# A change to a kernel

A Trainium2 kernel in raw Bass. Each change is traced through the code before it is run; then its result is given, and at the end why.

## The inputs

From the reference program:

~~~python
D_MODEL = 1024
BATCH = 1
SEQ = 512
DEPTH = 1
DEC_BATCH = 8
DEC_SEQ = 1
PAST_LEN = 256
PAGE_SIZE = 128
HEAD_DIM = 64
H_FOX = 8
H_NSA = 8
H_KV = 2
GQA_GROUP = H_NSA // H_KV
W_FOX = H_FOX * HEAD_DIM
W_NSA = H_NSA * HEAD_DIM
W_KV = H_KV * HEAD_DIM
D_FF = 2816
CMP_STRIDE = 16
CMP_LEN = 32
CMP_RATIO = CMP_LEN // CMP_STRIDE
CMP_HIDDEN = HEAD_DIM
SLC_LEN = 64
SLC_TOPN = 16
WINDOW = 512
ROPE_THETA = 10000.0
Q_BLOCK = 128
EPS = 1e-6
NEG = -1e30
FORCE_SCORE = 1e4
N_PAGES = PAST_LEN // PAGE_SIZE
N_POOL = (5 * DEC_BATCH * N_PAGES + 3) // 4
WIN_BUF = min(WINDOW, PAST_LEN)
IN_SPLITS = (W_FOX, W_FOX, W_FOX, H_FOX, W_NSA, 6 * W_KV, 3 * H_NSA)
IN_COLS = W_FOX * 3 + H_FOX + W_NSA + 6 * W_KV + 3 * H_NSA
kernel_name = 'hymba_fox_nsa_macaron_decode_step'
~~~

The reference program's inputs, by name, type and shape:

~~~text
x_prompt: float32 [1, 512, 1024]
x_sample: float32 [8, 1, 1024]
cache_fox_kv: float32 [1, 20, 128, 2, 8, 64]
cache_fox_logf: float32 [1, 20, 128, 8]
cache_nsa_kv: float32 [1, 20, 128, 4, 2, 64]
state_nsa_win_kv: float32 [1, 8, 256, 2, 2, 64]
page_table: int32 [8, 2]
g_ffn1_pre: float32 [1, 1024]
w_ffn1_gate: float32 [1, 1024, 2816]
w_ffn1_up: float32 [1, 1024, 2816]
w_ffn1_down: float32 [1, 2816, 1024]
g_ffn1_post: float32 [1, 1024]
g_mix_pre: float32 [1, 1024]
w_in: float32 [1, 1024, 2848]
b_fox_f: float32 [1, 8]
w_cmpk_1: float32 [1, 2048, 64]
w_cmpk_2: float32 [1, 64, 64]
pe_cmpk: float32 [1, 32, 64]
w_cmpv_1: float32 [1, 2048, 64]
w_cmpv_2: float32 [1, 64, 64]
pe_cmpv: float32 [1, 32, 64]
g_fox_out: float32 [1, 512]
g_nsa_out: float32 [1, 512]
w_out: float32 [1, 1024, 1024]
g_mix_post: float32 [1, 1024]
g_ffn2_pre: float32 [1, 1024]
w_ffn2_gate: float32 [1, 1024, 2816]
w_ffn2_up: float32 [1, 1024, 2816]
w_ffn2_down: float32 [1, 2816, 1024]
g_ffn2_post: float32 [1, 1024]
~~~

## The kernel

This version passes the check below. Parts that the changes do not touch are left out, as marked.

~~~python
from contextlib import ExitStack
import numpy as np
import concourse.bass as bass
from concourse import mybir
F32 = mybir.dt.float32
F32R = mybir.dt.float32r
BF16 = mybir.dt.bfloat16
I32 = mybir.dt.int32
ALU = mybir.AluOpType
ACT = mybir.ActivationFunctionType
AX = mybir.AxisListType
P = 128
D_MODEL, SEQ, DEC, PAST, PAGE = 1024, 512, 8, 256, 128
TOK = SEQ + DEC
HALF = TOK // 2
DH, HF, HN, HKV = 64, 8, 8, 2
D_FF = 2816
CMP_STRIDE, CMP_LEN = 16, 32
THETA, EPS, NEG = 10000.0, 1e-6, -1e30
KT = D_MODEL // P
# ... lines 21 to 24 left out
NPG = PAST // PAGE
NPAGE = DEC * NPG
N_POOL = (5 * NPAGE + 3) // 4
NEWK = PAST + 1
N_CMP = (SEQ - CMP_LEN) // CMP_STRIDE + 1
N_CMP_S = (PAST - CMP_LEN) // CMP_STRIDE + 1
XLEN = SEQ + DEC * PAST + CMP_LEN
# ... lines 32 to 37 stand in the diff
NPROJ = len(TILES)
ROPED = ("nq", "cmpk", "slck", "wink")
AUXED = ROPED + ("fg", "fv", "slcv", "winv")
STACKED = ("fq", "nq", "fk", "slck", "wink")
STORED = {5 + n: ("fox", n) for n in range(8)}
STORED.update({17: ("nsa", 0), 20: ("nsa", 1), 18: ("nsa", 2), 21: ("nsa", 3), 19: ("win", 0), 22: ("win", 1)})
# ... lines 44 to 46 left out
GAINS = ["ffn1_pre", "ffn1_post", "mix_pre", "out", "mix_post", "ffn2_pre", "ffn2_post"]
FFN_ITEMS = 2 * FT + 2 * 2 * KT
IT_PROJ = FFN_ITEMS
IT_OUT = IT_PROJ + NPROJ
IT_F2 = IT_OUT + KT
N_ITEMS = IT_F2 + FFN_ITEMS
FFN_STEPS = FFN_ITEMS // 2
def const_columns():
    at, out = 0, {}
# ... lines 56 to 67 left out
def transfers():
    out, k = [], 0
    for f in (1, 2):
        part = []
# ... lines 72 to 82 left out
def unit(v):
    if v < 4 * HF:
        return True, v // 4, 0, v % 4, v // 4
    w = v - 4 * HF
    return False, w // 8, (w // 4) % 2, w % 4, HF + w // 4
# ... lines 88 to 91 left out
        self.kind, self.g, self.size, before, gates = phase
# ... lines 93 to 107 left out
def layer_kernel(nc, I, O):
    with ExitStack() as ctx:
        made = {}
        def sem(name):
            if name not in made:
                made[name] = ctx.enter_context(nc.semaphore(name))
            return made[name]
# ... lines 115 to 126 left out
        class Region:
            def __init__(self, start, size):
                self.at, self.end = start, start + size
            def put(self, name, shape, dt):
                here = self.at
                size = int(np.prod(shape[1:])) * (2 if dt == BF16 else 4)
                self.at += -(-size // 32) * 32
                assert self.at <= self.end, (name, self.at, self.end)
                return nc.alloc_sbuf_tensor_at(name, shape, dt, offset=here)
        cc, ncol = const_columns()
        kept = cc["causal"][0]
        tile_b = TOK * 4
# ... lines 139 to 146 left out
        row_max = fixed.put("row_max", [P, 96], F32)
# ... lines 148 to 150 left out
        fk_new = fixed.put("fk_new", [P, 4, DEC], F32)
        nk_new = fixed.put("nk_new", [P, 2, DEC], F32)
        fq_new = fixed.put("fq_new", [P, 4, DEC], F32)
        nq_new = fixed.put("nq_new", [P, 4, DEC], F32)
        fg_new = fixed.put("fg_new", [P, DEC], F32)
        pages = fixed.put("pages", [1, NPAGE], I32)
        dense = Region(fixed.end, 3 * KT * tile_b + 8 * 4096)
        H = dense.put("H", [P, KT, TOK], F32)
        xh0 = dense.at
# ... lines 160 to 165 stand in the diff
        a0, asize = dense.end, base + room - dense.end
        ffn = Region(a0, asize)
# ... lines 168 to 176 left out
        att = Region(a0, asize)
        OT = att.put("OT", [P, 8, TOK], F32)
# ... lines 179 to 181 left out
        KST = att.put("KST", [P, 8, SEQ], F32R)
        v0 = att.at
        VT = att.put("VT", [P, QT, 512], F32)
        p0 = att.at
        PTS = att.put("PTS", [P, 2, QT, SEQ], F32)
        t0 = att.at
        TR = att.put("TR", [P, 4, TOK], F32)
        r0 = att.at
# ... lines 190 to 195 stand in the diff
        RS = rope.put("RS", [P, TOK], F32)
        fgr = Region(p0, 16384)
        LF = [fgr.put(f"LF{i}", [P, TOK], F32) for i in range(5)]
        cum_hi = fgr.put("cum_hi", [P, SEQ], BF16)
# ... lines 200 to 207 stand in the diff
        PC = cs.put("PC", [P, QT, HN, 32], F32)
        PCT = cs.put("PCT", [P, 2, SEQ], F32)
        cv = Region(v0, 8192)
        kc_new = cv.put("kc_new", [P, P], F32)
# ... lines 212 to 229 stand in the diff
        KW = dk.put("KW", [P, DEC, NEWK], F32)
        PZ[1] = dk.put("PZS", [P, NPG, DEC * ROWS], F32)
        OS = dk.put("OS", [ROWS, 2, DH], F32)
        dp = Region(p0, 16384)
        KD = dp.put("KD", [P, DEC, KCMP], F32)
        PZ[0] = dp.put("PZF", [P, NPG, DEC * ROWS], F32)
        LFS = dp.put("LFS", [ROWS, NEWK], F32)
# ... lines 237 to 258 left out
        ps = ctx.enter_context(nc.psum_tensor("ps", [P, 8, 512], F32))
# ... lines 260 to 275 left out
        def view(ap, start, dims):
            return bass.AP(ap.tensor, ap.offset + start, [list(ap.ap[0])] + dims)
# ... lines 278 to 292 left out
        w_hi, w_lo = sem("w_hi"), sem("w_lo")
        used = sem("items_used")
# ... lines 295 to 297 left out
        def splitter(eng, part):
            def write(k, par, slot, count, j, width):
                if not isinstance(k, int) or k >= 2:
                    eng.wait_ge(used, k - 1)
                if part == "hi":
                    eng.wait_ge(w_raw[slot], count)
                    nc.scalar.copy(WH[:, par, 0:width], RAW[:, slot, j, 0:width]).then_inc(w_hi, 1)
                else:
                    eng.wait_ge(w_hi, k + 1)
                    nc.vector.tensor_tensor(WL[:, par, 0:width], RAW[:, slot, j, 0:width],
                                            WH[:, par, 0:width], ALU.subtract).then_inc(w_lo, 1)
# ... lines 309 to 320 left out
        def stored_sem(j):
            name, n = STORED[j]
            if name == "nsa" and n < 2:
                return f"nsa{n}_stored"
            return f"r_stored{of_kind(j, ROPED) % 2}" if TILES[j] in ROPED else f"t_stored{j % 4}"
# ... lines 326 to 331 stand in the diff
            if run >= 2:
                eng.wait_ge(sem("att_pv"), run - 1)
# ... lines 334 to 337 left out
        def _(sp):
# ... lines 339 to 342 left out
            def stream(first, count):
                for d in range(first, first + count):
                    name, idx, k, n = dmas[d]
                    if d >= 2:
                        done = dmas[d - 2][2] + dmas[d - 2][3]
                        sp.wait_ge(w_hi, done)
                        sp.wait_ge(w_lo, done)
                    width = I["w_" + name].shape[-1]
                    sp.dma_start(RAW[:, d % 2, 0:n, 0:width], source(name, idx, n)).then_inc(w_raw[d % 2], 16)
            def stream_ffn(f, skip):
                for phase in ffn_phases():
# ... lines 354 to 359 left out
                    with sp.Fori(0, (size - 4) // 2) as i:
                        for j in (0, 1):
                            d = first + 2 + j
                            sp.wait_ge(w_hi, i * 4 + (k - 2 + 2 * j))
                            sp.wait_ge(w_lo, i * 4 + (k - 2 + 2 * j))
# ... lines 365 to 367 left out
            sp.dma_start(gains[:, :], I["gains"]).then_inc(sem("gains_in"), 16)
            sp.dma_start(H[:, 0:2, :], I["x"][:, 0:2, :]).then_inc(sem("x_in0"), 16)
            stream(0, 1)
            for q in range(1, 4):
                sp.dma_start(H[:, 2 * q:2 * q + 2, :], I["x"][:, 2 * q:2 * q + 2, :]).then_inc(
                    sem(f"x_in{q}"), 16)
            sp.dma_start(C[:, :], I["consts"][:, 0:kept]).then_inc(sem("consts_in"), 16)
            stream(1, 1)
            sp.dma_start(pages[:, :], I["pages"]).then_inc(sem("pages_in"), 16)
            sp.dma_start(O["win_old"], I["win_old"]).then_inc(sem("old_stored"), 16)
            stream_ffn(0, True)
            n_in = (NPROJ + 1) // 2
            mid = FFN_STEPS
# ... lines 381 to 436 stand in the diff
            sp.wait_ge(sem("old_stored"), 16)
        @block.scalar
        def _(act):
            split, split_behind = splitter(act, "hi")
# ... lines 441 to 448 left out
            def rstd(s, kind, factor, dst, done):
                act.wait_ge(sem(kind), since(kind, s, 1))
                e = 1 if factor == 4 else 0
                nc.scalar.activation(two(ST[:, 0, :]), halves(2), ACT.Ln, scale=factor / D_MODEL,
                                     bias=const("eps")[:, e:e + 1]).then_inc(sem(kind + "_ln"), 1)
                act.wait_ge(sem(kind + "_ln"), since(kind + "_ln", s, 1))
                nc.scalar.activation(dst, ST[:, 0, :], ACT.Exp, scale=-0.5).then_inc(sem(done), 1)
# ... lines 456 to 514 left out
            def store(j):
                if j in STORED:
                    name, n = STORED[j]
                    src = RO[:, of_kind(j, ROPED) % 2, :] if TILES[j] in ROPED else TR[:, j % 4, :]
                    act.dma_start(O[name][n], src).then_inc(sem(stored_sem(j)), 16)
# ... lines 520 to 538 left out
            def softplus():
                act.wait_ge(sem("lf_abs"), 1)
                nc.scalar.activation(LF[2][32:40, :], LF[1][32:40, :], ACT.Exp, scale=-1.0).then_inc(
                    sem("lf_exp"), 1)
                act.wait_ge(sem("lf_exp"), 1)
                nc.scalar.activation(LF[3][32:40, :], LF[2][32:40, :], ACT.Ln,
                                     bias=ones[32:40, 0:1]).then_inc(sem("lf_ln"), 1)
            def forget_out():
                act.wait_ge(sem("lf_done"), 1)
                act.dma_start(O["logf"], LF[4][32:40, :]).then_inc(sem("lf_stored"), 16)
                act.wait_ge(sem("new_cleared"), 1)
# ... lines 550 to 556 stand in the diff
                        stacks(j)
                        store(j)
# ... lines 559 to 565 left out
            def pair_out(t):
                act.wait_ge(sem("att_pv"), runs_of_pair(t)[-1] + 1)
                nc.scalar.copy(OT[:, t, 0:SEQ], ps[:, 6 + t % 2, :]).then_inc(sem("att_out"), 1)
            def attention(u0, u1, pairs):
                pairs = list(pairs)
                for v in range(u0, u1 + 3):
                    if v < u1:
                        W = P * (unit(v)[3] + 1)
# ... lines 574 to 580 stand in the diff
                    if w >= u0 and w % 2:
                        turn_out(act, nc.scalar.copy, w, "att_odd_out")
# ... lines 583 to 588 left out
            project(NB1, NPROJ)
            for n in (0, 1):
                act.wait_ge(sem(f"r_stored{n}"), max(stored_count(j) for j in STORED
                                                     if stored_sem(j) == f"r_stored{n}"))
            act.wait_ge(sem("nsa0_stored"), 16)
# ... lines 594 to 602 stand in the diff
                nc.scalar.copy(KCS[64 * kv:64 * kv + 64, kv, 0:32],
                               ps[64 * kv:64 * kv + 64, 0, 0:32]).then_inc(sem("kc_hi"), 1)
# ... lines 605 to 607 left out
            for h in range(HN):
                act.wait_ge(sem("cmp_scored"), h + 1)
# ... lines 610 to 612 left out
            nc.scalar.activation(PC[:, :, :, :], SCM[:, :, :, :], ACT.Exp).then_inc(sem("cmp_exp"), 1)
            for g in (0, 1):
                act.wait_ge(sem("cmp_back"), g + 1)
                nc.scalar.copy(PCT[:, g, :], ps[:, 6 + g, :]).then_inc(sem("cmp_pct"), 1)
            for n, (a, b) in enumerate(((0, NEWK), (0, NEWK), (0, NEWK), (NEWK, KCMP))):
# ... lines 618 to 620 left out
                nc.scalar.activation(dst[:, a:b], src, ACT.Exp, bias=dmax[:, n:n + 1],
                                     accum_out=dsum[:, n:n + 1]).then_inc(sem("d_exp"), 1)
            for n in range(3):
                act.wait_ge(sem("d_turned"), n + 1)
                for g in range(NPG):
                    act.wait_ge(sem(f"pz_cleared{n}"), 1)
                    q = nc.scalar.copy(view(PZ[n][:, g, :], 0, [[ROWS + HF, DEC], [1, HF]]),
# ... lines 628 to 633 stand in the diff
                    dst = OACC[:, g, :] if t == 0 else OSQ[:, t - 1, :]
                    if g == 1 and t > 0:
                        act.wait_ge(sem("oacc"), t)
                    nc.scalar.activation(dst, OT[:, 4 * g + t, :], ACT.Square).then_inc(sem("osq"), 1)
            for g in (0, 1):
                act.wait_ge(sem("oss"), g + 1)
                nc.scalar.activation(two(OR[:, g, :]), halves(2 + g), ACT.Ln, scale=1.0 / 512,
                                     bias=const("eps")[:, 0:1]).then_inc(sem("oss_ln"), 1)
                act.wait_ge(sem("oss_ln"), g + 1)
                nc.scalar.activation(OR[:, g, :], OR[:, g, :], ACT.Exp, scale=-0.5).then_inc(sem("orstd"), 1)
            for t in range(8):
                act.wait_ge(sem("onormed"), t + 1)
                nc.scalar.activation(XH[:, t, :], OT[:, t, :], ACT.Copy, scale=gain("out", t)).then_inc(
# ... lines 647 to 654 left out
            for t in range(KT):
                act.wait_ge(sem("mixed"), since("mixed", "c", t + 1))
                act.dma_start(O["y"][:, t, :], H[:, t, :]).then_inc(sem("y_stored"), 16)
        @block.vector
        def _(dve):
            split, split_behind = splitter(dve, "lo")
# ... lines 661 to 691 left out
            def ffn(f, s):
                def body(st):
                    k = st.M * 2 + IT_F[f]
                    if st.kind == "gu":
                        dve.wait_ge(used, k + 1)
# ... lines 697 to 699 left out
                        dve.wait_ge(used, k + 2)
# ... lines 701 to 711 left out
                    dve.wait_ge(used, k + 2)
# ... lines 713 to 727 left out
            def rope_part(j):
# ... lines 729 to 737 left out
                for i in before:
                    dve.wait_ge(sem(stored_sem(i)), stored_count(i))
                nc.vector.tensor_tensor(RO[:, r % 2, :], RC[:, :], RS[:, :], ALU.add).then_inc(sem("roped"), 1)
            def stacks(j):
# ... lines 742 to 749 left out
                for h in range(2):
                    part = slice(64 * h, 64 * h + 64)
# ... lines 752 to 761 left out
            def forget_arguments():
                r = slice(32, 32 + HF)
                bias = gains[r, KT * len(GAINS):KT * len(GAINS) + 1]
# ... lines 765 to 793 left out
            def project(j0, j1):
                for j in range(j0, j1 + 1):
                    if j < j1:
                        dve.wait_ge(used, IT_PROJ + j + 1)
                        if j >= 4:
                            old = j - 4
                            if old in STORED and TILES[old] not in ROPED:
                                dve.wait_ge(sem(stored_sem(old)), stored_count(old))
# ... lines 802 to 804 left out
                                dve.wait_ge(sem("turned_out"), 1)
                        nc.vector.tensor_tensor(two(TR[:, j % 4, :]), halves(j % 2), two(R1[:, :]),
# ... lines 807 to 814 stand in the diff
                        if j == 1:
                            forget_arguments()
# ... lines 817 to 824 left out
            def attention(u0, u1):
                for v in range(u0, u1 + 3):
# ... lines 827 to 833 stand in the diff
                        dve.wait_ge(sem("att_exp"), u + 1)
                        nc.vector.reciprocal(row_inv[:, u:u + 1], row_sum[:, u:u + 1]).then_inc(
                            sem("att_inv"), 1)
# ... lines 837 to 842 stand in the diff
            attention(0, 4 * HF)
# ... lines 844 to 853 stand in the diff
                nc.vector.tensor_tensor(KCS[64 - 64 * kv:128 - 64 * kv, kv, 0:32],
                                        ps[64 * kv:64 * kv + 64, 0, 0:32],
                                        KCS[64 * kv:64 * kv + 64, kv, 0:32], ALU.subtract).then_inc(
# ... lines 857 to 859 left out
            for h in range(HN):
# ... lines 861 to 875 left out
            link(nc.vector.reduce_sum(csum[:, :, :], PC[:, :, :, :], AX.X))
            link(nc.vector.reciprocal(csum[:, :, :], csum[:, :, :]))
            link(nc.vector.tensor_tensor(cinv[:, :, :], view(gates[:, :, :], 0, [[24, QT], [3, HN]]),
                                         csum[:, :, :], ALU.mult))
# ... lines 880 to 907 stand in the diff
            link(nc.vector.reduce_sum(picked[:, :], GB[:, :, :], AX.X))
            link(nc.vector.tensor_copy(LFS[:, PAST:NEWK], picked[:, 3:4]))
            dve.wait_ge(sem("lf_in"), 16 * NPAGE)
            link(nc.vector.tensor_tensor_scan(CUMS[:, :], view(ones[0:ROWS, :], 0, [[0, NEWK]]), LFS[:, :],
                                              0.0, ALU.mult, ALU.add))
            dve.wait_ge(sem("kf_scored"), DEC)
            link(nc.vector.tensor_tensor(SC[0][:, :], ps[0:ROWS, 0, 0:NEWK], CUMS[:, :], ALU.subtract))
            nc.vector.reduce_max(dmax[:, 0:1], SC[0][:, :], AX.X, negate=True).then_inc(sem("d_max"), 1)
            for n, bank, a, b in ((1, 2, 0, NEWK), (3, 2, NEWK, KCMP), (2, 3, 0, NEWK)):
                dve.wait_ge(sem("d_scored"), bank - 1)
                nc.vector.reduce_max(dmax[:, n:n + 1], ps[0:ROWS, bank, a:b], AX.X, negate=True).then_inc(
# ... lines 919 to 943 left out
            link(nc.vector.tensor_tensor(EN[:, :, :], view(ps[0:ROWS, 0, :], 0, [[DH, HKV], [1, DH]]),
                                         view(const("is_kv")[0:ROWS, :], 0, [[1, HKV], [0, DH]]), ALU.mult))
            nc.vector.tensor_tensor(OS[:, 1, :], EN[:, 0, :], EN[:, 1, :], ALU.add).then_inc(sem("d_o"), 1)
            for g in (0, 1):
                dve.wait_ge(sem("d_ot"), g + 1)
                for j in (0, 1):
                    q = nc.vector.tensor_copy(
# ... lines 951 to 956 stand in the diff
                    if g + t > 1:
# ... lines 958 to 960 left out
            for t in range(9):
                if t < 8:
                    dve.wait_ge(sem("orstd"), t // 4 + 1)
                    nc.vector.tensor_tensor(OT[:, t, :], OT[:, t, :], OR[:, t // 4, :], ALU.mult).then_inc(
# ... lines 965 to 968 left out
            for t in range(KT):
                dve.wait_ge(used, IT_OUT + t + 1)
# ... lines 971 to 976 left out
        def _(pool):
# ... lines 978 to 1012 left out
            def attention(u0, u1):
                for u in range(u0, u1):
                    fox, h, br, i, _ = unit(u)
                    W = P * (i + 1)
# ... lines 1017 to 1020 left out
                    else:
                        c = 3 * h + 1 + br
                        nc.gpsimd.tensor_scalar(PR[:, u % 4, 0:W], PR[:, u % 4, 0:W], row_inv[:, u:u + 1],
                                                gates[:, i, c:c + 1], ALU.mult, ALU.mult).then_inc(
                            sem("att_scaled"), 1)
            ffn(0, "a")
# ... lines 1027 to 1041 stand in the diff
            for t in range(KT):
                accumulate("b", t, t % 2, t)
# ... lines 1044 to 1047 left out
        def _(pe):
            def ready(k):
                pe.wait_ge(w_hi, k + 1)
                pe.wait_ge(w_lo, k + 1)
            def products(par, n, xh, xl, slot, first=True, last=True, kt0=0, arrived=None):
# ... lines 1053 to 1062 left out
                q.then_inc(used, 1)
# ... lines 1064 to 1134 left out
            def project(j0, j1):
# ... lines 1136 to 1145 left out
                turn(j1 - 1)
            def scores(v):
                fox, h, br, i, _ = unit(v)
# ... lines 1149 to 1157 stand in the diff
                if fox:
                    nc.tensor.matmul(bank[:, 0:W], selb[:, h * P:h * P + P], cumb[:, 0:W],
                                     start=False, stop=False, skip_group_check=True)
                nc.tensor.matmul(bank[:, W - P:W], identb[:, :], causalb[:, :], start=False, stop=True,
                                 skip_group_check=True).then_inc(sem("att_scored"), 1)
            def turn_p(w):
                i = unit(w)[3]
# ... lines 1165 to 1171 left out
            def weigh(run, kb):
                fox, h, br, _, _ = unit(4 * run)
                t, j = (h // 2) + (0 if fox else 4), h % 2
                c = h * DH if fox else br * P + (h // 4) * DH
                if kb == 0:
                    pe.wait_ge(sem("att_even_out"), 2 * run + 2)
                    pe.wait_ge(sem("att_odd_out"), 2 * run + 2)
                    if t >= 2 and j == 0 and br == 0:
                        pe.wait_ge(sem("att_out"), t - 1)
                q = nc.tensor.matmul(ps[64 * j:64 * j + 64, 6 + t % 2, kb * P:SEQ], VT[:, kb, c:c + DH],
                                     PTS[:, run % 2, kb, kb * P:SEQ], start=kb == 0 and br == 0,
# ... lines 1183 to 1188 stand in the diff
                    if v < u1:
                        scores(v)
                    if v - 3 >= u0:
# ... lines 1192 to 1197 stand in the diff
            pe.wait_ge(sem("stack_lo"), of_kind(NB1, STACKED))
            pe.wait_ge(sem("projected"), NB1)
# ... lines 1200 to 1203 left out
            pe.wait_ge(sem("att_out"), 4)
            pe.wait_ge(sem("att_even_out"), 2 * HF)
            project(NB1, NPROJ)
            pe.wait_ge(sem("stack_lo"), of_kind(NPROJ, STACKED))
# ... lines 1208 to 1221 stand in the diff
                             start=True, stop=True).then_inc(sem("cmp_kv"), 1)
            pe.wait_ge(sem("cmp_gelu"), 2)
            nc.tensor.matmul(ps[0:32, 1, 0:P], HID[1][:, 0:32], W2[:, 1, :],
                             start=True, stop=True).then_inc(sem("cmp_kv"), 1)
            nc.tensor.matmul(ps[:, 2, 0:P], HID[1][:, 32:160], W2[:, 1, :],
# ... lines 1227 to 1231 left out
            for h in range(HN):
                if h >= 4:
                    pe.wait_ge(sem("cmp_sct"), h - 3)
                for part in (0, 1):
                    q = nc.tensor.matmul(ps[:, h % 4, :], KCS[:, h // 4, :], QST[:, h, part, :],
                                         start=part == 0, stop=part == 1)
                q.then_inc(sem("cmp_scored"), 1)
            pe.wait_ge(sem("cmp_sct"), HN)
            for i in range(QT):
                for g in (0, 1):
# ... lines 1242 to 1247 stand in the diff
                    q = nc.tensor.transpose(ps[:, 6 + g, i * P:i * P + P],
                                            PC[:, i, 4 * g:4 * g + 4, :].rearrange("p h n -> p (h n)"), ident)
# ... lines 1250 to 1256 stand in the diff
            for c in range(4):
                q = nc.tensor.matmul(ps[0:ROWS, 1, c * DEC:(c + 1) * DEC],
# ... lines 1259 to 1272 stand in the diff
                q = nc.tensor.matmul(ps[0:ROWS, 2, 0:KCMP], QBN[:, b * ROWS:(b + 1) * ROWS], KD[:, b, :],
                                     start=b == 0, stop=b == DEC - 1)
            q.then_inc(sem("d_scored"), 1)
            pe.wait_ge(sem("kw_in"), 16)
            pe.wait_ge(sem("kw_new"), 1)
            for b in range(DEC):
                q = nc.tensor.matmul(ps[0:ROWS, 3, 0:NEWK], QBN[:, b * ROWS:(b + 1) * ROWS], KW[:, b, :],
                                     start=b == 0, stop=b == DEC - 1)
            q.then_inc(sem("d_scored"), 1)
# ... lines 1282 to 1296 left out
            pe.wait_ge(sem("vf_in"), 16 * NPAGE)
# ... lines 1298 to 1303 left out
            pe.wait_ge(sem("vs_in"), 16 * NPAGE)
# ... lines 1305 to 1353 left out
        for part in range(3):
# ... lines 1355 to 1365 left out
def lay_out(x):
# ... lines 1367 to 1377 left out
    bias = np.zeros((P, 1), np.float32)
    bias[32:32 + HF, 0] = get("b_fox_f")[0]
    out["gains"] = np.concatenate(cols + [bias], axis=1)
    for f in (1, 2):
# ... lines 1382 to 1384 left out
        for g, size in enumerate(GROUPS):
            part = items(down[r:r + size * P])
# ... lines 1387 to 1389 left out
    fox = 3 * HF * DH
    nq = fox + HF
    kv = nq + HN * DH
# ... lines 1393 to 1400 left out
    w1, w2 = np.zeros((2, P, CMP_LEN, P), np.float32), np.zeros((P, 2, P), np.float32)
# ... lines 1402 to 1422 left out
OUTPUTS = {"y": (P, KT, TOK), "fox": (8, P, TOK), "logf": (HF, TOK), "nsa": (4, P, TOK), "win": (2, P, TOK),
           "win_old": (DEC * PAST, 2 * P)}
def kernel(**inputs):
# ... lines 1426 to 1429 left out
    I = {n: nc.dram_tensor(f"in_{n}", a.shape, mybir.dt.from_np(a.dtype), kind="ExternalInput").ap()
         for n, a in arrays.items()}
    O = {n: nc.dram_tensor(f"out_{n}", s, F32, kind="ExternalOutput").ap() for n, s in OUTPUTS.items()}
# ... lines 1433 to 1436 left out
    fox = got["fox"].reshape(2, HF, DH, TOK).transpose(3, 0, 1, 2)
    logf = got["logf"].T
    nsa = got["nsa"].reshape(4, HKV, DH, TOK).transpose(3, 0, 1, 2)
# ... lines 1440 to 1449 left out
~~~

## The check

Each version is built for the chip and then run in the instruction-level simulator with its race detector on. The run must end, and the outputs must be finite and agree with the reference within bounds. A version can fail by a data race, a semaphore race, a deadlock, NaN or inf, wrong values, a read of memory that it has not written, or a refusal by the build. The simulator fills memory that was never written with NaN and refuses most reads of bytes that still belong to an earlier tile. The race detector takes semaphore waits and drains, with what follows from them, as order. Queue order serves between TensorE's matmuls and transposes, except in the row-tile case below; on another engine it does not order a compute instruction's write after an earlier compute instruction's read, whatever the distance. It also counts as data races, when nothing orders them, two engines on one PSUM bank and 32-partition quadrant, reads included; two matmuls from different row tiles of one tiling mode into one bank and quadrant; and two Pool instructions in which different Q7 cores both read or both write the same 16 partitions, the cores being counted from each operand's start partition. A wait on an engine's compute instruction covers its earlier compute instructions. Most reads of SBUF or PSUM bytes last written under another tensor's name are refused, padding included.

## Change 1, to the kernel above

~~~diff
--- before.py
+++ after.py
@@ -32,6 +32,8 @@
 N_WIN = (XLEN - CMP_LEN) // CMP_STRIDE + 1
 KCMP = NEWK + N_CMP_S
 ROWS = DEC * HF
+KF_SLOTS = 5
+HID_FROM, HID_PER_UNIT = 52, 2
 TILES = (["fg"] + ["fq"] * 4 + ["fk"] * 4 + ["fv"] * 4
          + ["nq"] * 4 + ["cmpk", "slck", "wink", "cmpv", "slcv", "winv"])
 NB1 = 13
@@ -160,6 +162,7 @@
         XH = dense.put("XH", [P, KT, TOK], F32R)
         xl0 = dense.at
         XL = dense.put("XL", [P, KT, TOK], F32R)
+        w_at = dense.at
         RAW = dense.put("RAW", [P, 2, 2, KT * P], F32)
         WH = dense.put("WH", [P, 2, KT * P], F32R)
         WL = dense.put("WL", [P, 2, KT * P], F32R)
@@ -190,6 +193,8 @@
         PR = att.put("PR", [P, 4, SEQ], F32)
         att.at = r0 + 4 * tile_b
         v_new = att.put("v_new", [DEC, 768], F32)
+        HID = [att.put("HIDK", [P, N_WIN], F32), att.put("HIDV", [P, N_WIN], F32)]
+        W2 = att.put("W2", [P, 2, P], F32)
         rope = Region(r0, 4 * tile_b)
         RO = rope.put("RO", [P, 2, TOK], F32)
         RC = rope.put("RC", [P, TOK], F32)
@@ -200,8 +205,11 @@
         late = fgr.put("late", [P, P + HF * P], F32)
         W1 = [nc.alloc_sbuf_tensor_at("W1K", [P, CMP_LEN, P], F32, offset=xh0),
               nc.alloc_sbuf_tensor_at("W1V", [P, CMP_LEN, P], F32, offset=xl0)]
-        cx = Region(p0, 16384 + 4 * tile_b)
-        X = [cx.put("XK", [P, XLEN], F32), cx.put("XV", [P, XLEN], F32)]
+        stage = Region(w_at, 8 * 4096)
+        X = [stage.put("XK", [P, XLEN], F32), stage.put("XV", [P, XLEN], F32)]
+        QBF = stage.put("QBF", [P, 4, DEC * ROWS], F32)
+        QBN = stage.put("QBN", [P, DEC * ROWS], F32)
+        KF = Region(w_at, 2 * XLEN * 4).put("KF", [P, KF_SLOTS, 4, NEWK], F32)
         cs = Region(k0, 16384)
         SCT = cs.put("SCT", [P, 2, SEQ], F32)
         SCM = cs.put("SCM", [P, QT, HN, 32], F32)
@@ -212,18 +220,12 @@
         vc_new = cv.put("vc_new", [P, P], F32)
         KCS = cv.put("KCS", [P, 2, P], F32R)
         VCZ = cv.put("VCZ", [P, 4, P], F32)
-        HID = [cv.put("HIDK", [P, N_WIN], F32), cv.put("HIDV", [P, N_WIN], F32)]
-        pe_bias = cv.put("pe_bias", [P, 2], F32)
         cmax = cv.put("cmax", [P, QT, HN], F32)
         csum = cv.put("csum", [P, QT, HN], F32)
         cinv = cv.put("cinv", [P, QT, HN], F32)
-        W2 = cv.put("W2", [P, 2, P], F32)
         VF = [nc.alloc_sbuf_tensor_at("VF0", [P, 8, 512], F32, offset=xh0),
               nc.alloc_sbuf_tensor_at("VF1", [P, 8, 512], F32, offset=xl0)]
         dq = Region(q0, 32768)
-        KF = dq.put("KF", [P, 4, 4, NEWK], F32)
-        QBF = dq.put("QBF", [P, 4, DEC * ROWS], F32)
-        QBN = dq.put("QBN", [P, DEC * ROWS], F32)
         PZ = [None, None, dq.put("PZW", [P, NPG, DEC * ROWS], F32)]
         SC = [None, None, dq.put("SW", [ROWS, NEWK], F32)]
         dk = Region(k0, 16384)
@@ -326,6 +328,8 @@
         def stored_count(j):
             return 16 * (1 + sum(stored_sem(i) == stored_sem(j) for i in STORED if i < j))
         POST = {"a": "ffn1_post", "b": "mix_post", "c": "ffn2_post"}
+        def score_bank(v):
+            return v % 4 if unit(v)[0] else (v - 4 * HF) % 3
         def turn_out(eng, copy, w, name):
             _, _, _, i, run = unit(w)
             eng.wait_ge(sem("att_turned"), w + 1)
@@ -381,56 +385,59 @@
             stream(mid, 3)
             sp.wait_ge(sem("rstd"), since("rstd", "a", 1))
             sp.dma_start(late[:, :], I["consts"][:, kept:ncol]).then_inc(sem("late_in"), 16)
-            stream(mid + 3, n_in - 1)
+            stream(mid + 3, n_in - 3)
             sp.wait_ge(sem("pages_in"), 16)
             page = [sp.value_load(pages[0:1, n:n + 1], min_val=0, max_val=N_POOL - 1) for n in range(NPAGE)]
             sp.wait_ge(used, IT_OUT)
+            sp.wait_ge(w_hi, IT_OUT)
+            sp.wait_ge(w_lo, IT_OUT)
+            sp.dma_start(W2[:, :, :], I["w2"]).then_inc(sem("w2_in"), 16)
             for n in (0, 1):
-                sp.dma_start(W1[n][:, :, :], I["w1"][n]).then_inc(sem(f"w1_in{n}"), 16)
-            sp.wait_ge(sem("att_pv"), HF + 2 * HN)
-            sp.wait_ge(sem("att_out"), 8)
-            sp.dma_start(W2[:, :, :], I["w2"]).then_inc(sem("w2_in"), 16)
-            for name in sorted({stored_sem(j) for j in STORED}):
-                sp.wait_ge(sem(name), max(stored_count(j) for j in STORED if stored_sem(j) == name))
-            for n in (0, 1):
-                sp.dma_start(X[n][:, 0:SEQ], O["nsa"][n, :, 0:SEQ]).then_inc(sem(f"cmp_in{n}"), 16)
-                sp.dma_start(X[n][:, SEQ + DEC * PAST:XLEN], I["pe"][n]).then_inc(sem(f"cmp_in{n}"), 16)
+                sp.dma_start(W1[n][:, :, :], I["w1"][n]).then_inc(sem(f"cmp_in{n}"), 16)
                 for g in range(NPAGE):
                     sp.dma_start(X[n][:, SEQ + g * PAGE:SEQ + (g + 1) * PAGE],
                                  I["nsa_t"][bass.ds(page[g], 1), :, n, :].rearrange("a p n -> p (a n)")
                                  ).then_inc(sem(f"cmp_in{n}"), 16)
+                sp.dma_start(X[n][:, SEQ + DEC * PAST:XLEN], I["pe"][n]).then_inc(sem(f"cmp_in{n}"), 16)
+                sp.wait_ge(sem(f"nsa{n}_stored"), 16)
+                sp.dma_start(X[n][:, 0:SEQ], O["nsa"][n, :, 0:SEQ]).then_inc(sem(f"cmp_in{n}"), 16)
+            def fox_keys(b):
+                for h in range(NPG):
+                    sp.dma_start(KF[:, b % KF_SLOTS, :, h * PAGE:(h + 1) * PAGE],
+                                 I["fox_k"][bass.ds(page[b * NPG + h], 1)].rearrange("a p t n -> p (a t) n")
+                                 ).then_inc(sem(f"kf_in{b % KF_SLOTS}"), 16)
             sp.wait_ge(sem("cmp_hid"), 2)
+            for b in range(KF_SLOTS):
+                fox_keys(b)
+            for g in range(NPAGE):
+                sp.dma_start(VF[g // 8][:, g % 8, :],
+                             I["fox_v"][bass.ds(page[g], 1)].rearrange("a p n -> p (a n)")
+                             ).then_inc(sem("vf_in"), 16)
+            sp.wait_ge(sem("att_pv"), HF + 2 * HN)
+            for name in sorted({stored_sem(j) for j in STORED}):
+                sp.wait_ge(sem(name), max(stored_count(j) for j in STORED if stored_sem(j) == name))
             for g in range(NPAGE):
                 b, h = g // NPG, g % NPG
                 sp.dma_start(LFS[HF * b:HF * b + HF, h * PAGE:(h + 1) * PAGE],
                              I["fox_lf"][bass.ds(page[g], 1)].rearrange("a p n -> (a p) n")
                              ).then_inc(sem("lf_in"), 16)
+            for g in range(NPAGE):
+                b, h = g // NPG, g % NPG
                 sp.dma_start(KD[:, b, h * PAGE:(h + 1) * PAGE],
                              I["nsa_t"][bass.ds(page[g], 1), :, 2, :].rearrange("a p n -> p (a n)")
                              ).then_inc(sem("kd_in"), 16)
-            sp.wait_ge(sem("cmp_scored"), HN)
-            for b in range(4):
-                for h in range(NPG):
-                    sp.dma_start(KF[:, b, :, h * PAGE:(h + 1) * PAGE],
-                                 I["fox_k"][bass.ds(page[b * NPG + h], 1)].rearrange("a p t n -> p (a t) n")
-                                 ).then_inc(sem(f"kf_in{b}"), 16)
+            for b in range(KF_SLOTS, DEC):
+                sp.wait_ge(sem("kf_scored"), b + 1 - KF_SLOTS)
+                fox_keys(b)
             for g in range(NPAGE):
-                sp.dma_start(VF[g // 8][:, g % 8, :],
-                             I["fox_v"][bass.ds(page[g], 1)].rearrange("a p n -> p (a n)")
-                             ).then_inc(sem("vf_in"), 16)
                 sp.dma_start(VS[:, g, :],
                              I["nsa_v"][bass.ds(page[g], 1)].rearrange("a p n -> p (a n)")
                              ).then_inc(sem("vs_in"), 16)
             sp.dma_start(VW[:, :, :], I["win_v"]).then_inc(sem("vw_in"), 16)
             sp.wait_ge(sem("cmp_pv"), 4)
             sp.dma_start(KW[:, :, 0:PAST], I["win_k"]).then_inc(sem("kw_in"), 16)
-            for b in range(4, DEC):
-                sp.wait_ge(sem("kf_scored"), b - 3)
-                for h in range(NPG):
-                    sp.dma_start(KF[:, b % 4, :, h * PAGE:(h + 1) * PAGE],
-                                 I["fox_k"][bass.ds(page[b * NPG + h], 1)].rearrange("a p t n -> p (a t) n")
-                                 ).then_inc(sem(f"kf_in{b % 4}"), 16)
-            stream(mid + n_in + 2, KT // 2 - 2)
+            sp.wait_ge(sem("d_scored"), 2)
+            stream(mid + n_in, KT // 2)
             stream_ffn(1, False)
             sp.wait_ge(sem("y_stored"), 16 * KT)
             sp.wait_ge(sem("lf_stored"), 16)
@@ -550,7 +557,8 @@
                 nc.scalar.copy(fg_new[32:40, :], LF[4][32:40, SEQ:TOK]).then_inc(sem("lf_new"), 1)
             def project(j0, j1):
                 for j in range(j0, j1):
-                    split(IT_PROJ + j + 2)
+                    if j + 2 < NPROJ:
+                        split(IT_PROJ + j + 2)
                     act.wait_ge(sem("projected"), j + 1)
                     kind = TILES[j]
                     if kind != "fg" and kind not in ROPED:
@@ -574,7 +582,7 @@
                         act.wait_ge(sem("att_max"), v + 1)
                         if v >= 4:
                             act.wait_ge(sem("att_turned"), v - 3)
-                        nc.scalar.activation(PR[:, v % 4, 0:W], ps[:, v % 4, 0:W], ACT.Exp,
+                        nc.scalar.activation(PR[:, v % 4, 0:W], ps[:, score_bank(v), 0:W], ACT.Exp,
                                              bias=row_max[:, v:v + 1], accum_out=row_sum[:, v:v + 1]).then_inc(
                             sem("att_exp"), 1)
                     w = v - 3
@@ -594,9 +602,9 @@
             act.wait_ge(sem("stack_lo"), of_kind(NPROJ, STACKED))
             attention(4 * HF, 96, range(4, 8))
             for n in (0, 1):
-                act.wait_ge(sem("pe_bias"), n + 1)
-                nc.scalar.activation(HID[n][:, :], ps[:, 4 + n, 0:N_WIN], ACT.Gelu_apprx_tanh,
-                                     bias=pe_bias[:, n:n + 1]).then_inc(sem("cmp_gelu"), 1)
+                act.wait_ge(sem("hid_out"), n + 1)
+                nc.scalar.activation(HID[n][:, 0:N_WIN - 1], HID[n][:, 0:N_WIN - 1], ACT.Gelu_apprx_tanh,
+                                     bias=HID[n][:, N_WIN - 1:N_WIN]).then_inc(sem("cmp_gelu"), 1)
             act.wait_ge(sem("cmp_kv"), 1)
             act.wait_ge(sem("kc_cleared"), 1)
             for kv in range(HKV):
@@ -628,6 +636,8 @@
                                        ps[:, 4 + n % 2, g * ROWS:(g + 1) * ROWS].rearrange(
                                            "p (b h) -> p b h", b=DEC))
                 q.then_inc(sem("d_pz"), 1)
+            split(IT_OUT)
+            split(IT_OUT + 1)
             act.wait_ge(sem("o_all"), 2)
             for g in (0, 1):
                 for t in range(4):
@@ -807,8 +817,9 @@
                                                 ALU.mult).then_inc(sem("projected"), 1)
                     if j > j0 and TILES[j - 1] in ROPED:
                         rope_part(j - 1)
+                    if j < min(j1, NPROJ - 2):
+                        split(IT_PROJ + j + 2)
                     if j < j1:
-                        split(IT_PROJ + j + 2)
                         dve.wait_ge(sem("projected"), j + 1)
                         if TILES[j] not in ROPED:
                             stacks(j)
@@ -827,7 +838,7 @@
                     if v < u1:
                         W = P * (unit(v)[3] + 1)
                         dve.wait_ge(sem("att_scored"), v + 1)
-                        nc.vector.reduce_max(row_max[:, v:v + 1], ps[:, v % 4, 0:W], AX.X,
+                        nc.vector.reduce_max(row_max[:, v:v + 1], ps[:, score_bank(v), 0:W], AX.X,
                                              negate=True).then_inc(sem("att_max"), 1)
                     u = v - 1
                     if u0 <= u < u1:
@@ -837,6 +848,10 @@
                     w = v - 3
                     if w >= u0 and w % 2 == 0:
                         turn_out(dve, nc.vector.tensor_copy, w, "att_even_out")
+                    for n in (0, 1):
+                        if v == HID_FROM + (n + 1) * CMP_LEN // HID_PER_UNIT:
+                            dve.wait_ge(sem("cmp_hid"), n + 1)
+                            nc.vector.tensor_copy(HID[n][:, :], ps[:, 3, 0:N_WIN]).then_inc(sem("hid_out"), 1)
             project(0, NB1)
             dve.wait_ge(sem("lf_stored"), 16)
             dve.wait_ge(sem("lf_new"), 1)
@@ -844,10 +859,15 @@
             project(NB1, NPROJ)
             dve.wait_ge(sem("turned_out"), of_kind(NPROJ, ("fg", "fv", "slcv", "winv")))
             attention(4 * HF, 96)
-            for n in (0, 1):
-                dve.wait_ge(sem("cmp_hid"), n + 1)
-                nc.vector.tensor_copy(pe_bias[:, n:n + 1], ps[:, 4 + n, N_WIN - 1:N_WIN]).then_inc(
-                    sem("pe_bias"), 1)
+            dve.wait_ge(sem("qb_cleared"), 1)
+            for h in range(HF):
+                part = slice(64 * (h % 2), 64 * (h % 2) + 64)
+                kv = slice(64 * (h // 4), 64 * (h // 4) + 64)
+                nc.vector.tensor_copy(view(QBF[part, h // 2, :], h, [[ROWS + HF, DEC]]), fq_new[part, h // 2, :])
+                q = nc.vector.tensor_copy(view(QBN[kv, :], h, [[ROWS + HF, DEC]]), nq_new[part, h // 2, :])
+            q.then_inc(sem("qb_filled"), 1)
+            for b in range(KF_SLOTS):
+                nc.vector.tensor_copy(KF[:, b, :, PAST], fk_new[:, :, b]).then_inc(sem("kf_new"), 1)
             dve.wait_ge(sem("kc_hi"), HKV)
             dve.wait_ge(sem("kc_new"), 1)
             for kv in range(HKV):
@@ -880,28 +900,19 @@
             link(nc.vector.tensor_tensor(PC[:, :, :, :], PC[:, :, :, :], by_row(cinv), ALU.mult))
             nc.vector.tensor_tensor(PC[:, :, :, :], PC[:, :, :, :], by_tile("cok"), ALU.mult).then_inc(
                 sem("cmp_p"), 1)
+            for b in range(KF_SLOTS, DEC):
+                dve.wait_ge(sem("kf_scored"), b + 1 - KF_SLOTS)
+                nc.vector.tensor_copy(KF[:, b % KF_SLOTS, :, PAST], fk_new[:, :, b]).then_inc(sem("kf_new"), 1)
             for t in range(4):
                 dve.wait_ge(sem("cmp_pv"), t + 1)
                 dve.wait_ge(sem("att_out"), 8)
-                nc.vector.tensor_tensor(OT[:, 4 + t, 0:SEQ], OT[:, 4 + t, 0:SEQ], ps[:, t, :],
+                nc.vector.tensor_tensor(OT[:, 4 + t, 0:SEQ], OT[:, 4 + t, 0:SEQ], ps[:, 1 + t, :],
                                         ALU.add).then_inc(sem("o_cmp"), 1)
-            dve.wait_ge(sem("qb_cleared"), 1)
-            for h in range(HF):
-                part = slice(64 * (h % 2), 64 * (h % 2) + 64)
-                kv = slice(64 * (h // 4), 64 * (h // 4) + 64)
-                nc.vector.tensor_copy(view(QBF[part, h // 2, :], h, [[ROWS + HF, DEC]]), fq_new[part, h // 2, :])
-                q = nc.vector.tensor_copy(view(QBN[kv, :], h, [[ROWS + HF, DEC]]), nq_new[part, h // 2, :])
-            q.then_inc(sem("qb_filled"), 1)
-            for b in range(4):
-                nc.vector.tensor_copy(KF[:, b, :, PAST], fk_new[:, :, b]).then_inc(sem("kf_new"), 1)
             dve.wait_ge(sem("kc_new"), 1)
             nc.vector.tensor_copy(KD[:, :, PAST], nk_new[:, 0, :])
             nc.vector.tensor_copy(KD[:, :, NEWK:KCMP], view(kc_new[:, :], 0, [[16, DEC], [1, N_CMP_S]])).then_inc(
                 sem("kd_new"), 1)
             nc.vector.tensor_copy(KW[:, :, PAST], nk_new[:, 1, :]).then_inc(sem("kw_new"), 1)
-            for b in range(4, DEC):
-                dve.wait_ge(sem("kf_scored"), b - 3)
-                nc.vector.tensor_copy(KF[:, b % 4, :, PAST], fk_new[:, :, b]).then_inc(sem("kf_new"), 1)
             dve.wait_ge(sem("d_picked"), 1)
             link(nc.vector.tensor_tensor(GB[:, :, :], view(ps[0:ROWS, 1, :], 0, [[DEC, 4], [1, DEC]]),
                                          view(const("is_b")[0:ROWS, :], 0, [[0, 4], [1, DEC]]), ALU.mult))
@@ -951,6 +962,8 @@
                         OT[64 * j:64 * j + 64, 4 * g:4 * g + 4, SEQ:TOK],
                         view(ps[0:DH, 4 + g, :], j, [[2, 4], [HF, DEC]]))
                 q.then_inc(sem("o_all"), 1)
+            split(IT_OUT)
+            split(IT_OUT + 1)
             for g in (0, 1):
                 for t in range(1, 4):
                     dve.wait_ge(sem("osq"), 4 * g + t + 1)
@@ -1027,15 +1040,15 @@
             after("a")
             attention(0, 4 * HF)
             project(NB1, NPROJ)
+            pool.wait_ge(used, IT_OUT)
+            nc.gpsimd.memset(QBF[:, :, :], 0.0)
+            nc.gpsimd.memset(QBN[:, :], 0.0).then_inc(sem("qb_cleared"), 1)
             attention(4 * HF, 96)
             pool.wait_ge(sem("att_pv"), HF + 2 * HN)
             nc.gpsimd.memset(KCS[:, :, :].bitcast(F32), 0.0).then_inc(sem("kc_cleared"), 1)
             nc.gpsimd.memset(VCZ[:, :, :], 0.0).then_inc(sem("vc_cleared"), 1)
-            pool.wait_ge(sem("cmp_hid"), 2)
             nc.gpsimd.memset(PZ[0][:, :, :], 0.0).then_inc(sem("pz_cleared0"), 1)
             pool.wait_ge(sem("cmp_scored"), HN)
-            nc.gpsimd.memset(QBF[:, :, :], 0.0)
-            nc.gpsimd.memset(QBN[:, :], 0.0).then_inc(sem("qb_cleared"), 1)
             nc.gpsimd.memset(PZ[2][:, :, :], 0.0).then_inc(sem("pz_cleared2"), 1)
             pool.wait_ge(sem("cmp_pv"), 4)
             nc.gpsimd.memset(PZ[1][:, :, :], 0.0).then_inc(sem("pz_cleared1"), 1)
@@ -1149,9 +1162,10 @@
                 W = P * (i + 1)
                 n = max(W, 2 * P)
                 k = h if fox else 2 * br + h // 4
-                if v >= 4:
-                    pe.wait_ge(sem("att_exp"), v - 3)
-                bank = ps[:, v % 4, :]
+                banks = 4 if fox else 3
+                if v >= banks:
+                    pe.wait_ge(sem("att_exp"), v - banks + 1)
+                bank = ps[:, score_bank(v), :]
                 for part in (0, 1):
                     nc.tensor.matmul(bank[:, 0:n], QST[:, h, part, i * P:i * P + P], KST[:, k, 0:n],
                                      start=part == 0, stop=False, skip_group_check=True)
@@ -1183,6 +1197,18 @@
                                      stop=kb == QT - 1 and (fox or br == 1), skip_group_check=True)
                 if kb == QT - 1:
                     q.then_inc(sem("att_pv"), 1)
+            def windows(step):
+                for k in range(step * HID_PER_UNIT, (step + 1) * HID_PER_UNIT):
+                    n, j = k // CMP_LEN, k % CMP_LEN
+                    if j == 0:
+                        pe.wait_ge(sem(f"cmp_in{n}"), 16 * (3 + NPAGE))
+                        if n:
+                            pe.wait_ge(sem("hid_out"), 1)
+                    q = nc.tensor.matmul(ps[:, 3, 0:N_WIN], W1[n][:, j, :],
+                                         view(X[n][:, :], j, [[CMP_STRIDE, N_WIN]]),
+                                         start=j == 0, stop=j == CMP_LEN - 1)
+                    if j == CMP_LEN - 1:
+                        q.then_inc(sem("cmp_hid"), 1)
             def attention(u0, u1):
                 parts = [(run, kb) for run in range(u0 // 4, u1 // 4) for kb in range(QT)]
                 for v in range(u0, u1 + 3):
@@ -1192,6 +1218,8 @@
                         turn_p(v - 3)
                     if v >= 4 * parts[0][0] + 8:
                         weigh(*parts.pop(0))
+                    if HID_FROM <= v < HID_FROM + 2 * CMP_LEN // HID_PER_UNIT:
+                        windows(v - HID_FROM)
                 for run, kb in parts:
                     weigh(run, kb)
             project(0, NB1)
@@ -1208,14 +1236,6 @@
             pe.wait_ge(sem("projected"), NPROJ)
             pe.wait_ge(sem("turned_out"), of_kind(NPROJ, ("fg", "fv", "slcv", "winv")))
             attention(4 * HF, 96)
-            for n in (0, 1):
-                pe.wait_ge(sem(f"w1_in{n}"), 16)
-                pe.wait_ge(sem(f"cmp_in{n}"), 16 * (2 + NPAGE))
-                for j in range(CMP_LEN):
-                    q = nc.tensor.matmul(ps[:, 4 + n, 0:N_WIN], W1[n][:, j, :],
-                                         view(X[n][:, :], j, [[CMP_STRIDE, N_WIN]]),
-                                         start=j == 0, stop=j == CMP_LEN - 1)
-                q.then_inc(sem("cmp_hid"), 1)
             pe.wait_ge(sem("w2_in"), 16)
             pe.wait_ge(sem("cmp_gelu"), 1)
             nc.tensor.matmul(ps[:, 0, 0:N_WIN - 1], W2[:, 0, :], HID[0][:, 0:N_WIN - 1],
@@ -1242,6 +1262,15 @@
                     q = nc.tensor.transpose(ps[:, 4 + i // 2, (i % 2) * 256 + g * P:(i % 2) * 256 + g * P + P],
                                             SCT[:, g, i * P:i * P + P], ident)
             q.then_inc(sem("cmp_rows"), 1)
+            pe.wait_ge(sem("qb_filled"), 1)
+            for b in range(DEC):
+                pe.wait_ge(sem(f"kf_in{b % KF_SLOTS}"), 16 * NPG * (b // KF_SLOTS + 1))
+                pe.wait_ge(sem("kf_new"), b + 1)
+                for t in range(4):
+                    q = nc.tensor.matmul(ps[0:ROWS, 0, 0:NEWK], QBF[:, t, b * ROWS:(b + 1) * ROWS],
+                                         KF[:, b % KF_SLOTS, t, :], start=b + t == 0,
+                                         stop=b == DEC - 1 and t == 3)
+                q.then_inc(sem("kf_scored"), 1)
             pe.wait_ge(sem("cmp_p"), 1)
             for g in (0, 1):
                 for i in range(QT):
@@ -1250,7 +1279,7 @@
                 q.then_inc(sem("cmp_back"), 1)
             for t in range(4):
                 pe.wait_ge(sem("cmp_pct"), t // 2 + 1)
-                nc.tensor.matmul(ps[:, t, :], VCZ[:, t, :], PCT[:, t // 2, :], start=True, stop=True).then_inc(
+                nc.tensor.matmul(ps[:, 1 + t, :], VCZ[:, t, :], PCT[:, t // 2, :], start=True, stop=True).then_inc(
                     sem("cmp_pv"), 1)
             pe.wait_ge(sem("o_cmp"), 4)
             pe.wait_ge(sem("lf_new"), 1)
@@ -1259,14 +1288,6 @@
                                      const("pick")[0:64, c * ROWS:(c + 1) * ROWS], fg_new[0:64, :],
                                      start=True, stop=True)
             q.then_inc(sem("d_picked"), 1)
-            pe.wait_ge(sem("qb_filled"), 1)
-            for b in range(DEC):
-                pe.wait_ge(sem(f"kf_in{b % 4}"), 16 * NPG * (b // 4 + 1))
-                pe.wait_ge(sem("kf_new"), b + 1)
-                for t in range(4):
-                    q = nc.tensor.matmul(ps[0:ROWS, 0, 0:NEWK], QBF[:, t, b * ROWS:(b + 1) * ROWS],
-                                         KF[:, b % 4, t, :], start=b + t == 0, stop=b == DEC - 1 and t == 3)
-                q.then_inc(sem("kf_scored"), 1)
             pe.wait_ge(sem("kd_in"), 16 * NPAGE)
             pe.wait_ge(sem("kd_new"), 1)
             for b in range(DEC):
~~~

### Trace

1. Hunks in order.
- Constants: KF_SLOTS=5, HID_FROM=52, two window matmuls per unit.
- Memory: w_at names the start of RAW/WH/WL. HID and W2 move behind v_new. X, QBF and QBN go over RAW/WH/WL, KF goes over X, and PZW and SW now start at q0.
- score_bank: nsa units use banks 0 to 2.
- SP: no early output weights. W1, X, KF, VF, LFS, KD, VS and VW are reordered, and stream(mid+n_in, 4) comes after d_scored 2.
- ACT and DVE: splits of IT_OUT and IT_OUT+1 are postponed; HID goes through a copy with hid_out; QBF and KF fills move earlier; o_cmp reads banks 1 to 4.
- Pool: the QBF and QBN memsets are earlier.
- PE: windows() runs in bank 3 inside attention, kf scoring moves before cmp_p, and cmp_pv writes banks 1+t.

2. Sizes. XLEN = 512+2048+32 = 2592, so N_WIN=161. XK and XV take 10368 B each, 20736 together. QBF takes 8192 and ends at 28928; QBN takes 2048 and ends at 30976, under 32768. KF is 5·4·257·4 = 20560, rounded to 20576, under 20736, so it stays clear of QBF. HID adds 672 twice and W2 adds 4096/4·1 for [2,128] fp32 = 1024, so att grows by 2368 B. The fixed region and room are left out, so that total cannot be formed.

3. Is RAW/WH/WL idle when X lands? NPROJ=23, n_in=12. stream(mid+3, 9) ends at mid+12, exactly the projection transfers. ACT splits while j+2<23, so its last item is IT_PROJ+22 = IT_OUT-1 and w_hi reaches IT_OUT. DVE's guard `j < min(j1, NPROJ - 2)` gives j 0..12, then 13..20, and w_lo also reaches IT_OUT. SP waits `used`, `w_hi` and `w_lo` at IT_OUT, which covers the reads of RAW, WH and WL. Pool waits only on used IT_OUT, but QBF and QBN lie at 20736..30976, inside WH and WL. PE waited on w_lo before its last product, so DVE's WH reads are behind it as well.

4. W1 over XH and XL: 16384 B in 16640, loaded after used IT_OUT, the last projection read. cmp_in{n} collects 1 (W1) + 16 pages + 1 (pe) + 1 (nsa) = 19 transfers, and PE waits `16 * (3 + NPAGE)` = 304, the full sum. The nsa rows are read from DRAM behind nsa{n}_stored 16, with one store on each. Their stores come from ACT's project, which waits on nothing of the windows.

5. Score banks. v=32 takes bank 0 and waits att_exp 30; v=33 bank 1 waits 31; v=34 bank 2 waits 32. All fox reads of those banks are then complete, the last fox probabilities having also been weighed before the projection. At v=60, bank 1 was last used by v=57, and the wait is att_exp 58, exactly unit 57. v=95 takes bank 0 after att_exp 93. DVE and ACT both take score_bank(v), and exp waits on att_max.

6. Windows. Steps v=52..83 make 64 matmuls. Step 67 ends n=0, step 83 ends n=1. Columns reach 31+160·16 = 2591, the last of X. Bank 3 has no other nsa writer among the printed lines, and a start in another bank does not clear its bits: the Trainium skill, in "PSUM — Partial Sum Buffer", limits the clear to one bank and the quadrants written. The turn bank lines are left out.

7. Could hid_out form a cycle? DVE copies at v=52+16=68 and v=84. At PE step 68, scores(68) and turn_p(65) come before windows(16), which waits hid_out 1. DVE's step 68 needs scored 69, the exponent of unit 67, and cmp_hid 1 from PE step 67; w=65 is odd and needs nothing of DVE. All of that precedes the PE wait. For v=84 the same holds, and no PE wait names hid_out 2. There is no cycle.

8. HID. The copy writes all 161 columns. ACT waits hid_out n+1, activates 160 columns in place and reads column 160 as bias, outside its output. PE's products read at most column 159. Bank 3 is rewritten by cmp scoring h=3 only after cmp_gelu 2, hence after both copies.

9. KF over X. SP waits cmp_hid 2, so W1 and X reads are done before KF and VF arrive. DVE writes column 256 after its own cmp_hid 2 wait at v=84; the DMAs write columns 0..255, disjoint bytes. Every column is written under the name KF. Slot 0 holds b=0, then b=5 after kf_scored 1; kf_in0 is waited at 32, then 64, with no mixing. b=7 uses slot 2 after kf_scored 3. kf_new reaches 8.

10. Can PE stall at b=5? It needs kf_new 6, which DVE issues after cmp_p. cmp_p needs cmp_rows (PE, earlier) and cmp_exp (ACT). SP needs att_pv 24, the stores and kf_scored 1 before fox_keys(5); 24 runs exist. PE waits on cmp_p only after the loop. QBF fill needs qb_cleared, issued by Pool before its second attention. The chain runs forward.

11. PSUM after the move. kf scores go to bank 0 after `cmp_sct` HN; h=4 in bank 0 is covered, as the reuse wait cmp_sct h-3 shows that this count frees a bank. Bank 0 then waits for DVE's subtract, with cmp_pv now in 1..4. Bank 4 held the row transposes; cmp_p from DVE follows SCM's exponent. The exact reads are left out, but PC comes from SCM. d_picked in bank 1 and scores in 2 and 3 follow o_cmp 4.

12. Moved loads. KD, LFS and PZF sit over PTS: SP and Pool wait att_pv 24. PZW at q0 waits cmp_scored 8. VS and VW, whose places are left out, follow kf_scored 3, which on PE comes after all attention and cmp scoring; stores out of TR were waited for as well. KW still waits cmp_pv 4. The removed att_out 8 wait guarded no printed destination here; DVE keeps its own.

13. Return of the weights. d_scored 2 is the last PE read of QBN and follows KF, so RAW may be filled. ACT's split(IT_OUT) waits w_raw, ordering its WH write after QBF reads; DVE's WL write waits w_hi. The third transfer needs w_hi and w_lo at IT_OUT+2, supplied by both postponed pairs; ACT's pair comes before its o_all wait and depends on SP past d_scored 2. DVE's pair comes after o_all and is not awaited by anything before it.

14. Weighing. No fault is found. The riskiest access is the KF load over X together with QBF over WH/WL; `sp.wait_ge(sem("cmp_hid"), 2)` and `pool.wait_ge(used, IT_OUT)` close those. What remains is unseen: room in att for 2368 more bytes, and scratch placed in left-out lines. The forecast is that the version passes.

Verdict before the run: it passes the check (chance of passing: 83 in 100).

### Result

The version passed the check.

## Why change 1 passed

A near version deadlocked:

~~~text
DeadlockException: Deadlock detected!
simulate(): machine quiescent with 33 timeline(s) still parked — deadlock:
  core 0 I-10275: parked on SemWait { wait: SyncWait { sync_type: semaphore, id: 218, ant_name: Some("kf_new"), wait_mode: sem_ge_imm, wait_value: Some(6), wait_reg: None }, receive_overhead_ns: 29 }
  core 0 I-1042: parked on SemWait { wait: SyncWait { sync_type: semaphore, id: 139, ant_name: Some("cmp_pv"), wait_mode: sem_ge_imm, wait_value: Some(4), wait_reg: None }, receive_overhead_ns: 0 }
[cut]
~~~

From that version to this one:

~~~diff
--- before.py
+++ after.py
@@ -901,4 +901,7 @@
             nc.vector.tensor_tensor(PC[:, :, :, :], PC[:, :, :, :], by_tile("cok"), ALU.mult).then_inc(
                 sem("cmp_p"), 1)
+            for b in range(KF_SLOTS, DEC):
+                dve.wait_ge(sem("kf_scored"), b + 1 - KF_SLOTS)
+                nc.vector.tensor_copy(KF[:, b % KF_SLOTS, :, PAST], fk_new[:, :, b]).then_inc(sem("kf_new"), 1)
             for t in range(4):
                 dve.wait_ge(sem("cmp_pv"), t + 1)
@@ -906,7 +909,4 @@
                 nc.vector.tensor_tensor(OT[:, 4 + t, 0:SEQ], OT[:, 4 + t, 0:SEQ], ps[:, 1 + t, :],
                                         ALU.add).then_inc(sem("o_cmp"), 1)
-            for b in range(KF_SLOTS, DEC):
-                dve.wait_ge(sem("kf_scored"), b + 1 - KF_SLOTS)
-                nc.vector.tensor_copy(KF[:, b % KF_SLOTS, :, PAST], fk_new[:, :, b]).then_inc(sem("kf_new"), 1)
             dve.wait_ge(sem("kc_new"), 1)
             nc.vector.tensor_copy(KD[:, :, PAST], nk_new[:, 0, :])
~~~

The easiest place to break was the order of the refill of `KF` against the compressed attention on the vector queue. PE now scores all eight `KF` blocks before `pe.wait_ge(sem("cmp_p"), 1)`, so every `cmp_pv` increment lies behind `pe.wait_ge(sem("kf_new"), b + 1)`. Five slots give `kf_new` 5. Block 5 needs 6, which only the DVE loop `for b in range(KF_SLOTS, DEC)` supplies. Here that loop follows the `cmp_p` increment and precedes `dve.wait_ge(sem("cmp_pv"), t + 1)`. Its first wait is `kf_scored` 1, already reachable, so PE gets 6, 7 and 8.

The near version had the loop after the `cmp_pv` loop. DVE then waits for `cmp_pv` 1, PE waits for `kf_new` 6 before it can issue any `cmp_pv` product, and the cycle closes. The message shows one end of the cycle: I-10275 is parked on `kf_new` 6, likely PE's wait, and I-1042 on `cmp_pv` 4, likely SP's or Pool's wait, a bystander. DVE's own `cmp_pv` wait is not in the printed part. The rule comes from the code: each queue takes its waits in order, so a wait may not precede the increment that its producer needs.

On a chip. No chip run of this version is shown, and a pass in the simulator leaves that open.

The trace in hindsight. The forecast was right. Step 10 decided it: it asked whether PE stalls at b=5, found that `kf_new` 6 comes from DVE after `cmp_p`, and that PE waits on `cmp_p` only after the loop. It did not name the following `cmp_pv` wait, which is the line that the near version put in front. The recount agrees: 30976 and 20576 bytes, 2368 bytes of growth, 304 for `cmp_in`, steps 67 and 83, `kf_in0` at 32 then 64, 24 runs. Steps 2, 6, 11 and 12 rested partly on left-out lines: the room in `att`, the banks of `turn_p`, the reads between `cmp_rows` and `cmp_p`, and the places of `VS` and `VW`. The pass settles those doubts for the simulator.

To carry over. When matmuls that use a slot ring move ahead of another product on PE, check that the queue refilling the ring issues each refill before any wait on that product, at the first block past the slot count.
